# A change to a kernel

A Trainium2 kernel in raw Bass. Each change is traced through the code before it is run; then its result is given, and at the end why.

## The inputs

From the reference program:

~~~python
D_MODEL = 1024
BATCH = 1
SEQ = 256
DEPTH = 2
GRID_W = 64
CTX_LEN = 256
HEAD_DIM = 64
EPS = 1e-6
NEG = -1e30
FOURIER_WIDTH = D_MODEL // 2
FOURIER_GROUPS = 4
FOURIER_GROUP_CH = FOURIER_WIDTH // FOURIER_GROUPS
WIN_Q_HEADS = (D_MODEL // 2) // HEAD_DIM
WIN_KV_HEADS = 2
WIN_RADIUS = 128
WIN_BLOCK = 128
EV_IN_WIDTH = FOURIER_WIDTH + (WIN_Q_HEADS + 2 * WIN_KV_HEADS) * HEAD_DIM
EV_OUT_WIDTH = FOURIER_WIDTH + WIN_Q_HEADS * HEAD_DIM
NA_HEADS = D_MODEL // HEAD_DIM
NA_KH = 8
NA_KW = 16
ROPE_THETA = 10000.0
ROPE_FREQS = HEAD_DIM // 4
D_FF = ((8 * D_MODEL // 3 + 255) // 256) * 256
N_EVEN = (DEPTH + 1) // 2
N_ODD = DEPTH // 2
DEPTH_2 = 1
N_META = 16
D_HY = 512
HY_GROUPS = 8
HY_SHORT = 3
HY_EMB = 33
HY_BANDS = (HY_EMB - 1) // 2
HY_FFN = 64
HY_TARGET = 1e-2
HY_DECAY_HI = 0.3
HY_DECAY_LO = 1.5
D_RG = 1024
RG_HEADS = 8
RG_HEAD_DIM = D_RG // RG_HEADS
RG_CONV = 4
RG_C = 8.0
PEER_HEADS = 8
N_KEYS = 128
N_EXPERTS = N_KEYS * N_KEYS
D_KEY = 256
def setup_inputs(seed=0):
    out = dict(first_inputs(seed))
    for name, value in second_inputs(seed + 1).items():
        if name != "x":
            out[name + "_2"] = value
    return out
def setup_inputs(seed=0):
    import zlib
    import numpy as np
    out = dict(_drawn_inputs(seed))
    spreads = {}
    factors = {'norm1_g': 5.924,
     'norm2_g': 3.662,
     'ev_q_norm': 8.0,
     'ev_k_norm': 8.0,
     'ev_sink': 8.0,
     'od_q_norm': 8.0,
     'od_k_norm': 8.0,
     'od_rel_bias': 8.0,
     'g_final_2': 24.985,
     'b_gate_2': 54.832,
     'hy_freq_2': 37.477,
     'rg_gate_b_2': 200.0,
     'g_ffn_2': 200.0,
     'meta_2': 8.0,
     'g_mix_2': 8.0,
     'hy_conv_b_2': 8.0,
     'hy_w1_2': 2.699,
     'hy_b1_2': 2.699,
     'hy_w2_2': 2.814,
     'hy_b2_2': 3.702,
     'hy_w3_2': 2.704,
     'hy_b3_2': 3.581,
     'rg_conv_b_2': 64.0,
     'rg_gate_w_2': 18.192,
     'rg_lambda_2': 60.672}
    for name, (base, spread) in spreads.items():
        noise = np.random.default_rng([zlib.crc32(name.encode()), seed]).standard_normal(out[name].shape)
        drawn = base * np.exp(spread * noise) if base else spread * noise
        out[name] = __import__('jax').numpy.asarray(drawn.astype(out[name].dtype))
    for name, factor in factors.items():
        out[name] = (out[name] * factor).astype(out[name].dtype)
    return out
~~~

## The kernel

This version passes the check below. Parts that the changes do not touch are left out, as marked.

~~~python
from contextlib import ExitStack
import numpy as np
import concourse.bass as bass
from concourse import mybir
F32 = mybir.dt.float32
F32R = mybir.dt.float32r
U32 = mybir.dt.uint32
ALU = mybir.AluOpType
ACT = mybir.ActivationFunctionType
AX = mybir.AxisListType.X
P = 128
D = 1024
DC = D // P
L = 256
# ... lines 15 to 23 left out
LT = META + L
# ... lines 25 to 47 left out
SLOT = {}
# ... lines 49 to 55 left out
ORD = {}
# ... lines 57 to 157 left out
def build(nc, t, out):
    with ExitStack() as ctx:
# ... lines 160 to 165 left out
        with nc.sbuf_tensor("residual_place", [P, H0], F32):
            with nc.sbuf_tensor("act_parts", [P, 2 * DC * T], F32R) as act_parts:
# ... lines 168 to 180 left out
        with nc.sbuf_tensor("mixer_rows_place", [P, NP0], F32):
            with nc.sbuf_tensor("n0_parts", [P, 2 * DC * LT], F32R) as n0_parts:
# ... lines 183 to 192 left out
        n2_parts = ctx.enter_context(nc.sbuf_tensor("n2_parts", [P, 2 * DC * L], F32R))
        w_parts = ctx.enter_context(nc.sbuf_tensor("w_parts", [P, PARTS * 2 * 1024], F32R))
        a_parts = ctx.enter_context(nc.sbuf_tensor("a_parts", [P, 3 * 2 * L], F32R))
        fin = act_parts[:, :].rearrange("p (h c n) -> p h c n", h=2, c=DC)
# ... lines 197 to 203 left out
        n0p = n0_parts[:, :].rearrange("p (h c n) -> p h c n", h=2, c=DC)
        MG = merge_rows[:, :].rearrange("p (c n) -> p c n", c=DC)
        n2p = n2_parts[:, :].rearrange("p (h c n) -> p h c n", h=2, c=DC)
# ... lines 207 to 337 left out
        fin_hi = sem("input_high_parts")
# ... lines 339 to 344 left out
        parts_begun = sem("expert_blocks_begun")
# ... lines 346 to 366 left out
        TERMS = ((0, 0), (0, 1), (1, 0))
# ... lines 368 to 452 left out
        def _(pe):
# ... lines 454 to 461 left out
            def project(name, count, rhs, w, start=0, until=None, normed_by=None):
                s0, n0 = SLOT[name], TILE[name]
                def tile(j, i=None):
                    wb = weights(s0 + j, i)
                    o = bank_of(n0 + j, i)
                    for k in range(DC):
                        if j == 0 and normed_by is not None:
                            pe.wait_ge(normed, DC * normed_by + k + 1)
                        mm = pe.matmul(o[:, 0:w], wb[:, k, :], rhs[:, k, :], start=(k == 0), stop=(k == DC - 1))
# ... lines 471 to 487 left out
            def packed(name, tiles, chunks, rhs, w):
                for m in range(tiles):
                    o = bank_of(TILE[name] + m)
                    for k in range(chunks):
                        b = m * chunks + k
                        if b % 8 == 0:
                            wb = weights(SLOT[name] + b // 8)
                        mm = pe.matmul(o[:, 0:w], wb[:, b % 8, :], rhs(m, k), start=(k == 0), stop=(k == chunks - 1))
# ... lines 496 to 498 left out
            def ada(phase, name, b, row, first, last):
                wb = weights(SLOT[name] + b).rearrange("p k m -> p (k m)")
                k = b % DC
                for half in range(2):
                    strip = 32 * ada_strip(k, half)
                    mm = pe.matmul(bank[ADA_BANKS[phase][half]][strip:strip + 32, :],
                                   cond[:, k, 10 - 2 * row:42 - 2 * row], wb[:, half * 512:(half + 1) * 512],
# ... lines 506 to 608 left out
            def v_by_token(h):
                for tt, b in enumerate(VBANKS[h]):
                    if b < LB:
                        pe.wait_ge(tile_free, max(n for n in range(TILE["od_in"] + 16) if n % LB == b) + 1)
                    elif h == 1:
                        pe.wait_ge(vt_copied, 1 + VBANKS[0].index(b) + 1)
                for kb in range(4):
                    wb = split_block(ORD["od_in"] + 16 + 4 * h + kb).rearrange("p h (a k) m -> p h a (k m)", a=2)
                    for kk in range(2):
                        c = 2 * kb + kk
                        for tt, b in enumerate(VBANKS[h]):
                            for n, (hw, hx) in enumerate(TERMS):
                                mm = pe.matmul(bank[b][:, :], fin[:, hx, c, tt * P:(tt + 1) * P], wb[:, hw, kk, :],
                                               start=(c == 0 and n == 0), stop=(c == DC - 1 and n == 2))
                                if kk == 0 and tt == 0 and n == 0:
                                    mm.then_inc(parts_begun, 1)
                            if c == DC - 1:
                                mm.then_inc(v_rows, 1)
                    if h == 0 and kb == 0:
                        qk_sum(1, 15)
            def attention(l):
                pr = projections[l]
                us = pairs(l)
                u0 = l * PAIRS
                if l == 0:
                    pe.wait_ge(qk_ready, 1)
                else:
                    pe.wait_ge(qk_normed, QKN[0] + QKN[1])
                pe.wait_ge(vt_copied, [1, 9][l])
                def scores(i):
                    pair, qt = us[i]
                    qc, kc = [(4 + pair, 8), (pair, 8 + pair)][l]
                    n = keys_of(l, qt)
                    for half in range(2):
                        if i >= 1:
                            pe.wait_ge(scores_read, 2 * (u0 + i - 1) + half + 1)
                        pe.matmul(bank[half][:, 0:n], pr[head(half), qc, qt * P:(qt + 1) * P], pr[head(half), kc, T - n:T],
                                  start=True, stop=True).then_inc(scores_ready, 1)
                def turn(i):
                    for half in range(2):
                        pe.wait_ge(probs_ready, 2 * (u0 + i) + half + 1)
                        if i >= 1:
                            pe.wait_ge(pt_copied, 2 * (u0 + i - 1) + half + 1)
                        for kt in range(keys_of(l, us[i][1]) // P):
                            mm = pe.transpose(bank[2 + half][:, kt * P:(kt + 1) * P],
                                              att[:, i % 4, half, kt * P:(kt + 1) * P], ident)
                        mm.then_inc(pt_ready, 1)
                def values(i):
                    pair, qt = us[i]
                    pe.wait_ge(pt_copied, 2 * (u0 + i) + 2)
                    if i >= 2:
                        pe.wait_ge(o_copied, u0 + i - 1)
                    n = keys_of(l, qt) // P
                    for kt in range(n):
                        for half in range(2):
                            mm = pe.matmul(bank[4 + i % 2][head(half), 0:P], V[l][:, 4 - n + kt, 0 if l == 0 else pair, head(half)],
                                           att_pt[:, i % 2, half, kt, :], start=(kt == 0), stop=(kt == n - 1))
                    mm.then_inc(o_ready, 1)
                for i in range(PAIRS + 3):
                    if i < PAIRS:
                        scores(i)
                        for f in fill[l][(1 - l) * EARLY:][i * GROUP:(i + 1) * GROUP]:
                            ada(*f)
                    if 0 <= i - 3 < PAIRS:
                        values(i - 3)
                    if 0 <= i - 2 < PAIRS:
                        turn(i - 2)
                pe.wait_ge(o_copied, u0 + PAIRS)
            def split_block(n, i=None, parts=None):
                pe.wait_ge(w_lo, n + 1 if i is None else i * RING + (n + 1))
                return (fwp if parts is None else parts)[n % PARTS].rearrange("p h (k m) -> p h k m", k=DC)
            def split_tile(name, j, w, i=None, k_norm=None):
                wb = split_block(ORD[name] + j, i)
                o = bank_of(TILE[name] + j, i)
                for k in range(DC):
                    if k_norm is not None:
                        pe.wait_ge(normed, DC * k_norm + k + 1)
                    for n, (hw, hx) in enumerate(TERMS):
                        mm = pe.matmul(o[:, 0:w], wb[:, hw, k, :], fin[:, hx, k, 0:w],
                                       start=(k == 0 and n == 0), stop=(k == DC - 1 and n == 2))
                        if k == 0 and n == 0:
                            mm.then_inc(parts_begun, 1)
                mm.then_inc(tile_ready, 1)
            def split_first(name, w, k_norm):
# ... lines 693 to 705 stand in the diff
                name = f"ffn_gu{l}"
                rounds = 2 * FC // RING
                split_first(name, w, 2 * l + 1)
                for j in range(2, RING):
                    split_tile(name, j, w)
                with pe.Fori(1, rounds) as i:
                    for j in range(RING):
                        split_tile(name, j, w, i)
                for j in range(rounds * RING, 2 * FC):
                    split_tile(name, j, w)
            def down(l, w):
                evacuated(pe, f"ffn_gu{l}", 2 * FC - 2)
                name = f"ffn_d{l}"
                for m in range(DC):
                    o = bank_of(TILE[name] + m)
                    for k in range(FC):
                        b = m * FC + k
                        if b % 8 == 0:
                            wb = split_block(ORD[name] + b // 8)
                        if m == 0 and k == FC - 1:
                            evacuated(pe, f"ffn_gu{l}", 2 * FC)
                        for n, (hw, hx) in enumerate(TERMS):
                            mm = pe.matmul(o[:, 0:w], wb[:, hw, b % 8, :], fhid[:, hx, k, 0:w],
                                           start=(k == 0 and n == 0), stop=(k == FC - 1 and n == 2))
                            if b % 8 == 0 and n == 0:
                                mm.then_inc(parts_begun, 1)
                    mm.then_inc(tile_ready, 1)
                if l == 0:
                    norm(2)
                    spread_rstd(2)
            pe.wait_ge(params_in, 32)
            pe.wait_ge(cond_ready, 1)
            for b in range(16):
                ada(0, "ada0a", b, b // DC, b // DC == 0, b // DC == 1)
                if b == 7:
                    norm(0)
                if b == 11:
                    spread_rstd(0)
            first_turn()
            for j in range(10):
                split_tile("ev_in", j, T, k_norm=0 if j == 0 else None)
                if j >= 5:
                    qk_sum(0, j - 5)
            fourier()
            v_turn()
            attention(0)
            pe.wait_ge(four_split, 4)
            for m in range(DC):
                wb = split_block(ORD["ev_out"] + m, None, owp)
                o = bank_of(TILE["ev_out"] + m)
                for c in range(DC):
                    for n, (hw, hx) in enumerate(TERMS):
                        mm = pe.matmul(o[:, 0:T], wb[:, hw, c, :], fin[:, hx, c, :],
                                       start=(c == 0 and n == 0), stop=(c == DC - 1 and n == 2))
                        if c == 0 and n == 0:
                            mm.then_inc(parts_begun, 1)
                mm.then_inc(tile_ready, 1)
                if m == 0:
                    ada_turn(1)
            norm(1)
            spread_rstd(1)
            gate_up(0, T)
            down(0, T)
            split_first("od_in", L, 2)
            for j in range(2, 16):
                split_tile("od_in", j, L if j < 8 else T)
                if j == 2:
                    qk_sum(1, 0)
                qk_sum(1, j - 1)
            for h in range(2):
                v_by_token(h)
            attention(1)
            project_and_sum("od_out", H[:, :, 0:L], L, 3, 2)
            gate_up(1, L)
            down(1, L)
            norm(4)
            spread_rstd(4)
            z = view(FILT0, LT, parts=EMB)
            w1 = view(FILT0 + LT, HF, parts=EMB)
            w2 = view(FILT0 + LT + HF, HF, parts=HF)
            w3 = view(FILT0 + LT + 2 * HF, 2 * HY, parts=HF + 1)
            hid = view(HID0, 4, LT)
            fcos, fsin = view(FCOS0, 3, FQ), view(FSIN0, 3, FQ)
            ut, ks = view(UT0, 3, HY), view(KS0, 2, 3, HY)
            def rg_gates(d):
                pe.wait_ge(xc_ready, d + 1)
                name = f"rg_gate{d}"
                for m in range(16):
                    o = bank_of(TILE[name] + m)
                    if m % 8 == 0:
                        wb = weights(SLOT[name] + m // 8)
                    xc = view(XC0, RC, LT)[:, m % 8, :]
                    for h in range(2):
                        a, b = h * LT // 2, (h + 1) * LT // 2
                        mm = pe.matmul(o[:, a:b], wb[:, m % 8, :], xc[:, a:b], start=True, stop=True)
                        if h == 0 and m % 8 == 0:
                            mm.then_inc(blocks_used, 1)
                    mm.then_inc(tile_ready, 1)
            def dft(n):
                kind, f = n // 3, n % 3
                src = [ut, ut, ks[:, 0], ks[:, 1]][kind]
                table = [fcos, fsin][kind % 2]
                k = (n - 6) % 12
                if k >= 2:
                    pe.wait_ge(dft_copied, k - 1)
                for tt in range(3):
                    mm = pe.matmul(bank[4 + k % 2][:, :], table[0:TTW[tt], tt, f * P:(f + 1) * P],
                                   src[0:TTW[tt], tt, :], start=(tt == 0), stop=(tt == 2))
                mm.then_inc(dft_ready, 1)
            def mix_first():
# ... lines 816 to 828 stand in the diff
                for name, j in MIX[a:b]:
                    wb = split_block(ORD[name] + j, None, mwp)
                    o = bank_of(TILE[name] + j)
                    for k in range(DC):
                        for n, (hw, hx) in enumerate(TERMS):
                            mm = pe.matmul(o[:, 0:LT], wb[:, hw, k, :], n0p[:, hx, k, :],
                                           start=(k == 0 and n == 0), stop=(k == DC - 1 and n == 2))
                            if k == 0 and n == 0:
                                mm.then_inc(parts_begun, 1)
                    mm.then_inc(tile_ready, 1)
            mix_first()
            mix(2, 16)
            rg_gates(0)
            pe.wait_ge(hyena_in, 16 * 7)
            pe.matmul(bank[3][0:HF, 0:LT], w1, z, start=True, stop=True).then_inc(hid_ready, 1)
            mix(16, 24)
            pe.wait_ge(hid_sin, 1)
            pe.matmul(bank[4][0:HF, 0:LT], w2, hid[0:HF, 0, :], start=True, stop=True).then_inc(hid_ready, 1)
            mix(24, 28)
            pe.wait_ge(hid_sin, 2)
            pe.wait_ge(bias_row, 1)
            for n in range(6):
                tt = n // 2
                if n >= 2:
                    pe.wait_ge(filt_read, n - 1)
                pe.matmul(bank[6 + n % 2][0:TTW[tt], :], hid[0:HF + 1, 2, tt * P:tt * P + TTW[tt]],
                          w3[:, (n % 2) * HY:(n % 2 + 1) * HY], start=True, stop=True).then_inc(filt_ready, 1)
                mix(28 + n, 29 + n)
            rg_gates(1)
            mix(34, 38)
            pe.wait_ge(filt_sums, 1)
            for n in range(6, 12):
                dft(n)
            mix(38, 44)
            pe.wait_ge(yr_ready, 1)
            rg = view(HFW0, RC, LT)[:, :, META:LT]
            project("rg_out", 8, rg, L, until=4)
            pe.wait_ge(vx_ready, 1)
            vx = view(VX0, HC, LT)
            for tt in range(3):
                if tt >= 1:
                    pe.wait_ge(ut_copied, tt)
                for c in range(HC):
                    mm = pe.transpose(bank[6 + tt % 2][0:TTW[tt], c * P:(c + 1) * P],
                                      vx[:, c, tt * P:tt * P + TTW[tt]], ident)
                mm.then_inc(ut_ready, 1)
            pe.wait_ge(ut_copied, 3)
            for n in range(6):
                dft(n)
            project("rg_out", 8, rg, L, start=4)
            pe.wait_ge(inverse_in, 32)
            pe.wait_ge(spec_ready, 1)
            yf = view(YF0, 2, 3, HY)
            inv = [view(ICOS0, 3, LT), view(ISIN0, 3, LT)]
            for c in range(HC):
                for n in range(6):
                    part, f = n // 3, n % 3
                    mm = pe.matmul(bank[4 + c][:, 0:LT], yf[:, part, f, c * P:(c + 1) * P], inv[part][:, f, :],
                                   start=(n == 0), stop=(n == 5))
                mm.then_inc(conv_ready, 1)
            pe.wait_ge(hyena_done, 1)
            yh = view(N0, HC, LT)
            packed("hy_out", DC, HC, lambda m, k: yh[:, k, META:LT], L)
            pe.wait_ge(merged, 1)
            project_and_sum("w_out2", MG, L, 5)
            q, kt_ = view(Q0, 16, L), view(KEYT0, 16, KEYS)
            def key_scores(g):
                evacuated(pe, "wq", 4 * g + 4)
                pe.wait_ge(keys_in, 16)
                for tt in range(QT):
                    n = QT * g + tt
                    if n >= 2:
                        pe.wait_ge(ks_copied, n - 1)
                    for j in range(4):
                        mm = pe.matmul(bank[4 + n % 2][:, j * KEYS:(j + 1) * KEYS], q[:, 4 * g + j, tt * P:(tt + 1) * P],
                                       kt_[:, 4 * g + j, :], start=True, stop=True)
                    mm.then_inc(ks_ready, 1)
            def query_first():
# ... lines 907 to 919 stand in the diff
                wb = split_block(ORD[name] + j, None, query_parts[name])
                o = bank_of(TILE[name] + j)
                for k in range(DC):
                    for n, (hw, hx) in enumerate(TERMS):
                        mm = pe.matmul(o[:, 0:L], wb[:, hw, k, :], n2p[:, hx, k, :],
                                       start=(k == 0 and n == 0), stop=(k == DC - 1 and n == 2))
                        if k == 0 and n == 0:
                            mm.then_inc(parts_begun, 1)
                mm.then_inc(tile_ready, 1)
            query_first()
            for j in range(2, 16):
                query_tile("wq", j)
                if j % 4 == 0 and j >= 4:
                    key_scores(j // 4 - 1)
            key_scores(3)
            for e in range(AHEAD):
                query_tile("peer0", e)
            evacuated(pe, "peer0", AHEAD)
            pe.wait_ge(picks_ready, 1)
            for n, at in enumerate((E1F0, E2F0, GV0)):
                for tt in range(QT):
                    mm = pe.transpose(bank[n][:, tt * P:(tt + 1) * P], view(at, QT, P)[:, tt, :], ident)
                mm.then_inc(picks_t, 1)
            pe.wait_ge(picks_copied, 3)
            one1, one2 = view(OH10, 16, P), second_rows[:, :].rearrange("p (j n) -> p j n", j=16)
            def gate_tokens(i=None):
                def at(v, per):
                    return v if i is None else i * per + v
                for h in range(2):
                    pe.wait_ge(oh1, at((h + 1) * OWN1, 2 * OWN1))
                    pe.wait_ge(oh2, at(h + 1, 2))
                    if i is not None:
                        pe.wait_ge(gate_copied, at(h - 1, 2))
                    for j in range(8):
                        if j == OWN1:
                            pe.wait_ge(oh1_act, at(h + 1, 2))
                        if j == OWNP:
                            pe.wait_ge(oh1_pool, at(h + 1, 2))
                        mm = pe.matmul(twins[h][:, j * P:(j + 1) * P], one1[:, 8 * h + j, :], one2[:, 8 * h + j, :],
                                       start=True, stop=True)
                    mm.then_inc(gate_psum, 1)
            gate_tokens()
            with pe.Fori(1, L // 16) as i:
                gate_tokens(i)
            acc = [bank[4 + n] for n in range(4)]
            for n in range(4):
                for j in range(4):
                    c, tt = (n % 2) * 4 + j, n // 2
                    mm = pe.matmul(acc[n][:, j * P:(j + 1) * P], HR[:, c, META + tt * P:META + (tt + 1) * P], ident,
                                   start=(j == 0), stop=False, skip_group_check=True)
            mm.then_inc(seeded, 1)
            pe.wait_ge(gate_copied, L // 8)
            B = ORD["peer"]
            def up(e, b, i=None):
                pe.wait_ge(w_lo, B + b + 1 if i is None else i * RING + (B + b + 1))
                w = wp[(B + b) % PARTS].rearrange("p h (k m) -> p h k m", k=DC)
                for k in range(DC):
                    for n, (hw, hx) in enumerate(TERMS):
                        mm = pe.matmul(bank[e % 3][:, 0:L], w[:, hw, k, :], n2p[:, hx, k, :],
                                       start=(k == 0 and n == 0), stop=(k == DC - 1 and n == 2))
                        if k == 0 and n == 0:
                            mm.then_inc(parts_begun, 1)
                mm.then_inc(eu_ready, 1)
            def spread(e, b, i=None, last=False):
                pe.wait_ge(ea_ready, e + 1 if i is None else i * 3 + (e + 1))
                pe.wait_ge(w_lo, B + b + 1 if i is None else i * RING + (B + b + 1))
                for n in range(4):
                    for m, (ha, hw) in enumerate(TERMS):
                        mm = pe.matmul(acc[n][:, :], ap_[:, e % 3, ha, (n // 2) * P:(n // 2 + 1) * P],
                                       wp[(B + b) % PARTS][:, hw, (n % 2) * 512:(n % 2 + 1) * 512], start=False,
                                       stop=(last and m == 2), skip_group_check=True)
                        if n == 0 and m == 0:
                            mm.then_inc(parts_begun, 1)
                    if last:
                        mm.then_inc(acc_ready, 1)
                if not last:
                    mm.then_inc(ev_used, 1)
            for e in range(AHEAD):
                spread(e, e)
            up(AHEAD, AHEAD)
# ... lines 1000 to 1011 left out
        def _(act):
# ... lines 1013 to 1031 left out
            def norm(k):
# ... lines 1033 to 1047 left out
                for c in range(DC):
                    act.wait_ge(scaled_ready, DC * k + c + 1)
                    if k >= 4:
                        act.activation([n0p, n2p][k - 4][:, 0, c, :], d["out"][:, c, :], ACT.Copy).then_inc(fin_hi, 1)
# ... lines 1052 to 1054 left out
                    for a, b, s in halves(d["n"]):
                        shift = MOD[:, d["layer"], 24 * d["which"] + c, s:s + 1]
                        if k == 0:
                            last = act.activation(fin[:, 0, c, a:b], raw[:, c, a:b], ACT.Identity, bias=shift,
                                                  scale=GA[:, 0, 0, c, s:s + 1])
                            continue
                        last = act.activation(fin[:, 0, c, a:b], raw[:, c, a:b], ACT.Identity, bias=shift)
                    last.then_inc(fin_hi, 1)
# ... lines 1063 to 1090 left out
            def v_rows_out(h):
                for tt, b in enumerate(VBANKS[h]):
# ... lines 1093 to 1118 left out
            def high(name, b, i=None, parts=None, begun=True):
# ... lines 1120 to 1122 left out
                if n >= PARTS and begun:
                    act.wait_ge(parts_begun, n - PARTS + 2 if i is None else i * RING + (n - PARTS + 2))
# ... lines 1125 to 1330 left out
            for n, at in enumerate((E1T0, E2T0, GT0)):
# ... lines 1332 to 1401 left out
        def _(dve):
# ... lines 1403 to 1423 left out
            def first_norm():
# ... lines 1425 to 1434 left out
                def low_part(c):
                    dve.wait_ge(fin_hi, c + 1)
                    dve.wait_ge(full_ready, c + 1)
                    tt_(fin[:, 1, c, :], full[:, c, :], fin[:, 0, c, :].bitcast(F32), ALU.subtract).then_inc(normed, 1)
# ... lines 1439 to 1459 left out
            def norm(k):
# ... lines 1461 to 1473 left out
                def low_part(c):
                    dve.wait_ge(fin_hi, DC * k + c + 1)
                    if k >= 4:
                        x = [n0p, n2p][k - 4]
                        tt_(x[:, 1, c, :], d["out"][:, c, :], x[:, 0, c, :].bitcast(F32), ALU.subtract).then_inc(normed, 1)
                        return
                    for a, b, s in halves(n):
                        last = stt(fin[:, 1, c, a:b], raw[:, c, a:b], shift(c, s),
                                   fin[:, 0, c, a:b].bitcast(F32), ALU.add, ALU.subtract)
# ... lines 1483 to 1500 left out
            def qk_norm(l):
# ... lines 1502 to 1507 left out
                for j, (c, w, g, sq_at, r_at) in enumerate(CHUNKS[l]):
# ... lines 1509 to 1521 left out
                for j, (c, w, g, sq_at, r_at) in enumerate(CHUNKS[0]):
# ... lines 1523 to 1528 left out
            def attention(l):
# ... lines 1530 to 1534 left out
                for i in range(PAIRS + 3):
# ... lines 1536 to 1566 left out
                    if 0 <= j < PAIRS:
                        pair, qt = us[j]
                        dve.wait_ge(o_ready, u0 + j + 1)
                        if l == 0:
                            o = bank[4 + j % 2][:, 0:P]
                            hi, lo = (fin[:, h, MIXC[0] + pair, qt * P:(qt + 1) * P] for h in range(2))
# ... lines 1573 to 1880 left out
            for g in range(PH // 2):
# ... lines 1882 to 1904 left out
                for half, (rank, dst) in enumerate(((CHF0, E1F0), (CLF0, E2F0))):
# ... lines 1906 to 2007 left out
        def _(pool):
# ... lines 2009 to 2022 left out
            def attention(l):
                for i, (pair, qt) in enumerate(pairs(l)):
                    if l == 0 and 4 <= i < 8:
                        c = i - 4
                        pool.wait_ge(f2_copied, 8)
                        pool.tensor_copy(fin[:, 0, c, :], FOUR[:, c, :]).then_inc(four_hi, 1)
                        pool.wait_ge(four_hi, c + 1)
                        pool.tensor_tensor(fin[:, 1, c, :], FOUR[:, c, :], fin[:, 0, c, :].bitcast(F32),
# ... lines 2031 to 2081 left out
            def stage(slot, j, i=None):
                w = 8 - OWNP
                for n, at in enumerate((E1T0, GT0)):
# ... lines 2085 to 2252 left out
~~~

## The check

Each version is built for the chip and then run in the instruction-level simulator with its race detector on. The run must end, and the outputs must be finite and agree with the reference within bounds. A version can fail by a data race, a semaphore race, a deadlock, NaN or inf, wrong values, a read of memory that it has not written, or a refusal by the build. The simulator fills memory that was never written with NaN and refuses most reads of bytes that still belong to an earlier tile. The race detector takes semaphore waits and drains, with what follows from them, as order. Queue order serves between TensorE's matmuls and transposes, except in the row-tile case below; on another engine it does not order a compute instruction's write after an earlier compute instruction's read, whatever the distance. It also counts as data races, when nothing orders them, two engines on one PSUM bank and 32-partition quadrant, reads included; two matmuls from different row tiles of one tiling mode into one bank and quadrant; and two Pool instructions in which different Q7 cores both read or both write the same 16 partitions, the cores being counted from each operand's start partition. A wait on an engine's compute instruction covers its earlier compute instructions. Most reads of SBUF or PSUM bytes last written under another tensor's name are refused, padding included.

## Change 1, to the kernel above

~~~diff
--- before.py
+++ after.py
@@ -693,13 +693,19 @@
                 wb = [split_block(ORD[name] + j) for j in range(2)]
                 o = [bank_of(TILE[name] + j) for j in range(2)]
                 for k in range(DC):
+                    pe.wait_ge(fin_hi, DC * k_norm + k + 1)
+                    hx = 0
+                    for j in range(2):
+                        for hw in range(2):
+                            mm = pe.matmul(o[j][:, 0:w], wb[j][:, hw, k, :], fin[:, hx, k, 0:w],
+                                           start=(k == 0 and hw == 0), stop=False)
+                            if (j, k, hw) == (0, 0, 0):
+                                mm.then_inc(parts_begun, 1)
                     pe.wait_ge(normed, DC * k_norm + k + 1)
+                    hw, hx = 0, 1
                     for j in range(2):
-                        for n, (hw, hx) in enumerate(TERMS):
-                            mm = pe.matmul(o[j][:, 0:w], wb[j][:, hw, k, :], fin[:, hx, k, 0:w],
-                                           start=(k == 0 and n == 0), stop=(k == DC - 1 and n == 2))
-                            if n == 0 and (j, k) in ((0, 0), (1, DC - 1)):
-                                mm.then_inc(parts_begun, 1)
+                        mm = pe.matmul(o[j][:, 0:w], wb[j][:, hw, k, :], fin[:, hx, k, 0:w],
+                                       start=False, stop=(k == DC - 1))
                         if k == DC - 1:
                             mm.then_inc(tile_ready, 1)
             def gate_up(l, w):
@@ -816,13 +822,19 @@
                 wb = [split_block(ORD["w_in2a"] + j, None, mwp) for j in range(2)]
                 o = [bank_of(TILE["w_in2a"] + j) for j in range(2)]
                 for k in range(DC):
+                    pe.wait_ge(fin_hi, DC * 4 + k + 1)
+                    hx = 0
+                    for j in range(2):
+                        for hw in range(2):
+                            mm = pe.matmul(o[j][:, 0:LT], wb[j][:, hw, k, :], n0p[:, hx, k, :],
+                                           start=(k == 0 and hw == 0), stop=False)
+                            if (j, k, hw) == (0, 0, 0):
+                                mm.then_inc(parts_begun, 1)
                     pe.wait_ge(normed, DC * 4 + k + 1)
+                    hw, hx = 0, 1
                     for j in range(2):
-                        for n, (hw, hx) in enumerate(TERMS):
-                            mm = pe.matmul(o[j][:, 0:LT], wb[j][:, hw, k, :], n0p[:, hx, k, :],
-                                           start=(k == 0 and n == 0), stop=(k == DC - 1 and n == 2))
-                            if n == 0 and (j, k) in ((0, 0), (1, DC - 1)):
-                                mm.then_inc(parts_begun, 1)
+                        mm = pe.matmul(o[j][:, 0:LT], wb[j][:, hw, k, :], n0p[:, hx, k, :],
+                                       start=False, stop=(k == DC - 1))
                         if k == DC - 1:
                             mm.then_inc(tile_ready, 1)
             def mix(a, b):
@@ -907,13 +919,19 @@
                 wb = [split_block(ORD["wq"] + j, None, query_parts["wq"]) for j in range(2)]
                 o = [bank_of(TILE["wq"] + j) for j in range(2)]
                 for k in range(DC):
+                    pe.wait_ge(fin_hi, DC * 5 + k + 1)
+                    hx = 0
+                    for j in range(2):
+                        for hw in range(2):
+                            mm = pe.matmul(o[j][:, 0:L], wb[j][:, hw, k, :], n2p[:, hx, k, :],
+                                           start=(k == 0 and hw == 0), stop=False)
+                            if (j, k, hw) == (0, 0, 0):
+                                mm.then_inc(parts_begun, 1)
                     pe.wait_ge(normed, DC * 5 + k + 1)
+                    hw, hx = 0, 1
                     for j in range(2):
-                        for n, (hw, hx) in enumerate(TERMS):
-                            mm = pe.matmul(o[j][:, 0:L], wb[j][:, hw, k, :], n2p[:, hx, k, :],
-                                           start=(k == 0 and n == 0), stop=(k == DC - 1 and n == 2))
-                            if n == 0 and (j, k) in ((0, 0), (1, DC - 1)):
-                                mm.then_inc(parts_begun, 1)
+                        mm = pe.matmul(o[j][:, 0:L], wb[j][:, hw, k, :], n2p[:, hx, k, :],
+                                       start=False, stop=(k == DC - 1))
                         if k == DC - 1:
                             mm.then_inc(tile_ready, 1)
             def query_tile(name, j):
~~~

### Trace

1. Hunks.
   - Hunk 1, `split_first` (used by `gate_up(0)`, `od_in`, `gate_up(1)`): adds a wait on `fin_hi`, issues the two terms that read `fin[:, 0]` before the wait on `normed`, and the `fin[:, 1]` term after it. It touches two PSUM banks `o[0]`, `o[1]`, weight blocks `wb[0]`, `wb[1]`, and `parts_begun`.
   - Hunk 2, `mix_first`: the same reordering with `n0p`, `mwp`, norm 4.
   - Hunk 3, `query_first`: the same with `n2p`, `query_parts["wq"]`, norm 5.
   - In all three, the increment condition goes from `(j, k) in ((0, 0), (1, DC - 1))` with `n == 0` to `(j, k, hw) == (0, 0, 0)`.

2. Are the three products the same? `TERMS` is (hw, hx) = (0,0), (0,1), (1,0). The new code issues (0,0) and (1,0) with `hx = 0`, then (0,1) with `hw, hx = 0, 1`. At k=0 that is two matmuls for j=0, two for j=1, then one each. For k=7 the same holds. Each bank receives 24 matmuls, as before. Only summation order changes.

3. Are the accumulation flags sound? `start=(k == 0 and hw == 0)` is true once per bank, on that bank's first matmul. `stop` is true only on the last, `hx = 1` at k=7. The groups for j=0 and j=1 are open together, but `bank_of` is called for consecutive tiles and the old code also held both open over all k. Their bodies are left out, but the pair of banks is unchanged. The Trainium skill's PSUM page says a second `first_mm` harms only a group in the same bank and quadrant, and the order of the two starts is still j=0 then j=1.

4. Is the early read of the high half covered? The writer in ACT's `norm(k)` is `act.activation(fin[:, 0, c, a:b], ...)` with `last.then_inc(fin_hi, 1)` once per c, after all halves. For k>=4 it is `act.activation([n0p, n2p][k - 4][:, 0, c, :], ...).then_inc(fin_hi, 1)`. So norm k chunk c raises the count to DC*k + c + 1. DVE's own `low_part` waits use the same numbers: `c + 1` for norm 0 and `DC * k + c + 1` later. For `gate_up(0)`, k_norm=1: waits 9, 10, ..., 16. For `od_in`, norm 2: 17 to 24. For `gate_up(1)`, norm 3: 25 to 32. `mix_first`: 33 to 40. `query_first`: 41 to 48. All are met by ACT increments alone. A wait on ACT's increment covers the high bytes, and PE touches no low bytes before `normed`. PE and DVE then only both read the high half. That suspicion closes on `last.then_inc(fin_hi, 1)`.

5. Is a later rewrite of `fin` still ordered? The PE reads all precede the same `tile_ready` increments at `k == DC - 1`, and those are still attached to the last matmul of each bank. For j=0 it fires after its last matmul, and j=1 likewise. Nothing is lost there.

6. Now `parts_begun`. The consumer in ACT's `high`: `if n >= PARTS and begun: act.wait_ge(parts_begun, n - PARTS + 2 ...)`. Block n takes the slot of block n-PARTS, and may do so once block n-PARTS+1 has begun. This presumes exactly one increment per block. Counting the printed producers:
   - `split_tile`: one per call.
   - `down`: one at each `b % 8 == 0`.
   - `v_by_token`: one per kb.
   - `ev_out`, `mix`, `query_tile`: one per block.
   - `up`, `spread`: one per block.
   - old `split_first`, `mix_first`, `query_first`: two per two blocks, (0,0) for the first block and (1,7) for the second.

   The new three bodies give one per two blocks: (j, k, hw) = (0,0,0) is met once, and no other line of the hunk increments `parts_begun`.

7. Does another line make up for the missing increment? The diff changes no wait, and `for j in range(2, RING): split_tile(name, j, w)` starts from j=2, so block 1 of each such stage stays uncounted. The deficit m is 1 after `gate_up(0)`'s `split_first`, 2 after `od_in`, 3 after `gate_up(1)`, 4 after `mix_first`, 5 after `query_first`. It never falls, as the waits are absolute (`i * RING + ...` in the loops too).

8. Is a deficit merely slower, or fatal? Say PE is about to use block n and has begun blocks 0..n-1. The count is then n - m. PE waits in `split_block`: `pe.wait_ge(w_lo, n + 1)`, which needs block n's staging. ACT's `high` for n needs n - PARTS + 2. So n - m >= n - PARTS + 2, that is PARTS >= m + 2. With m=5 it needs PARTS >= 7. The value of `PARTS` is left out. Running values:
   - PARTS = 2: m=1 already stops, at block 2 of `ffn_gu0`, whose staging waits for block 2 itself.
   - PARTS = 3: m=1 is just enough; with m=2, after `od_in`'s first two blocks, n asks for a count of n-1 while n-2 is the most available.
   - PARTS = 4: stops at `gate_up(1)` at the latest. PARTS = 5: at `mix_first` at the latest. PARTS = 6: at `query_first` at the latest.

   `w_parts` costs PARTS * 2 * 1024 * 4 = 8 KiB each per partition. Seven would be 56 KiB beside `n2_parts` (16 KiB) and the rest; that looks unlikely, though the total cannot be formed.

9. Does staging ahead on ACT make it better? No: ACT and DVE run their programs in order, and `high` calls stand between evacuations and norms. An ACT held at a `parts_begun` wait also holds later evacuations that PE may wait for, which can only bring the stop earlier. For a middle trip of the `Fori` loops the deficit is the same m, since both sides advance by RING.

10. Could the missing increment instead let a slot be overwritten early? Fewer increments make every wait later, never earlier. With the first increment still on block 0, a count of s0+2 is reached only when block s0+2 begins, by which time both blocks are read. No data race arises. The only incrementer of `parts_begun` remains TensorE, in issue order, so no semaphore race either.

11. Weighing: the reordered matmuls, flags and `fin_hi` waits hold. The fault is the lost second increment in five places, a lag that accumulates to 5 against a ring whose slack is PARTS - 2. ACT waits for a count that PE can give only after ACT has staged the block. The forecast is a deadlock, doubtful only if the unseen PARTS is 7 or more.

Verdict before the run: it deadlocks (chance of passing: 4 in 100).

### Result

The version deadlocked.

~~~text
DeadlockException: Deadlock detected!
simulate(): machine quiescent with 61 timeline(s) still parked — deadlock:
  core 0 I-12564: parked on SemWait { wait: SyncWait { sync_type: semaphore, id: 216, ant_name: Some("weight_high_parts"), wait_mode: sem_ge_imm, wait_value: Some(86), wait_reg: None }, receive_overhead_ns: 7 }
  core 0 I-14822: parked on SemWait { wait: SyncWait { sync_type: semaphore, id: 131, ant_name: Some("tile_free"), wait_mode: sem_ge_imm, wait_value: Some(70), wait_reg: None }, receive_overhead_ns: 8 }
  core 0 I-15131: parked on SemWait { wait: SyncWait { sync_type: semaphore, id: 217, ant_name: Some("weight_low_parts"), wait_mode: sem_ge_reg, wait_value: None, wait_reg: Some("SP_tmp_269") }, receive_overhead_ns: 0 }
[cut]
~~~

## Trying a fix

Steps 6 to 8 found it: one `parts_begun` per two blocks. `weight_high_parts` stops at a wait for 86, likely `od_in`'s second block; `split_first` needs both blocks first, so a deficit of 1 suffices. `tile_free` 70 likely follows; the list is cut. All three bodies need their second increment.

~~~diff
--- before.py
+++ after.py
@@ -697,5 +697,5 @@
                     hx = 0
                     for j in range(2):
-                        for hw in range(2):
+                        for hw in range(1 if (j, k) == (1, DC - 1) else 2):
                             mm = pe.matmul(o[j][:, 0:w], wb[j][:, hw, k, :], fin[:, hx, k, 0:w],
                                            start=(k == 0 and hw == 0), stop=False)
@@ -705,4 +705,7 @@
                     hw, hx = 0, 1
                     for j in range(2):
+                        if (j, k) == (1, DC - 1):
+                            pe.matmul(o[j][:, 0:w], wb[j][:, 1, k, :], fin[:, 0, k, 0:w],
+                                      start=False, stop=False).then_inc(parts_begun, 1)
                         mm = pe.matmul(o[j][:, 0:w], wb[j][:, hw, k, :], fin[:, hx, k, 0:w],
                                        start=False, stop=(k == DC - 1))
@@ -826,5 +829,5 @@
                     hx = 0
                     for j in range(2):
-                        for hw in range(2):
+                        for hw in range(1 if (j, k) == (1, DC - 1) else 2):
                             mm = pe.matmul(o[j][:, 0:LT], wb[j][:, hw, k, :], n0p[:, hx, k, :],
                                            start=(k == 0 and hw == 0), stop=False)
@@ -834,4 +837,7 @@
                     hw, hx = 0, 1
                     for j in range(2):
+                        if (j, k) == (1, DC - 1):
+                            pe.matmul(o[j][:, 0:LT], wb[j][:, 1, k, :], n0p[:, 0, k, :],
+                                      start=False, stop=False).then_inc(parts_begun, 1)
                         mm = pe.matmul(o[j][:, 0:LT], wb[j][:, hw, k, :], n0p[:, hx, k, :],
                                        start=False, stop=(k == DC - 1))
@@ -923,5 +929,5 @@
                     hx = 0
                     for j in range(2):
-                        for hw in range(2):
+                        for hw in range(1 if (j, k) == (1, DC - 1) else 2):
                             mm = pe.matmul(o[j][:, 0:L], wb[j][:, hw, k, :], n2p[:, hx, k, :],
                                            start=(k == 0 and hw == 0), stop=False)
@@ -931,4 +937,7 @@
                     hw, hx = 0, 1
                     for j in range(2):
+                        if (j, k) == (1, DC - 1):
+                            pe.matmul(o[j][:, 0:L], wb[j][:, 1, k, :], n2p[:, 0, k, :],
+                                      start=False, stop=False).then_inc(parts_begun, 1)
                         mm = pe.matmul(o[j][:, 0:L], wb[j][:, hw, k, :], n2p[:, hx, k, :],
                                        start=False, stop=(k == DC - 1))
~~~

Each pair again gives two increments. The second sits on a high-half matmul held back behind block 0's last read, so reuse of block 0's slot stays ordered, and `tile_ready` keeps its own matmul. Each bank still receives 24 products, with one start and one stop. The remaining risk is a hazard of the earlier PSUM writes in left-out lines, or a second fault behind the deadlock; both look small. Chance of passing: 90 in 100.

The patched version passed the check.

The pass confirms that the restored increments end the deadlock and that no race appears; the patched version was not run on a chip. The patch cures the fault. It gives up one early high-half matmul per pair, held back until after the last `normed` wait. "a deficit of 1 suffices" is counted here for `PARTS` = 3. That value and the place of the block behind the wait for 86 are guesses at left-out lines. The hunks were not tested singly.

## Why change 1 failed

The rule comes from the code: the absolute waits on `parts_begun` need the count to rise by one per block, and the increment for block 1 must come no earlier than block 0's last read, unless another wait orders the reuse of block 0's slot. Before the change the condition `(j, k) in ((0, 0), (1, DC - 1))` with `n == 0` gave both.

The arithmetic for the pair rests on two unprinted values. If numbering starts at 0, the printed loops give 10 + 8 + 44 + 22 = 84 blocks before `od_in`, whose pair is then 84 and 85. PE has begun 84 blocks but the count is 83. High part 85 needs 87 - PARTS, which is 84 if `PARTS` is 3. ACT therefore waits for PE.

A chip would hang too, since the Trainium skill's page on debugging hangs lists unsatisfiable semaphore waits as a cause.

The trace in hindsight. The forecast of a deadlock was right. Steps 6 and 7 decided it.

Step 8 is false in two places. "PARTS = 3: m=1 is just enough" holds for a single block. A pair starting at n needs the high part of n + 1 first, so a count of n + 3 - PARTS = n, against n - 1 available. It stops at the first pair of `od_in`, not after it. "PARTS = 2: m=1 already stops" blames the deficit, but a pair whose second block's `high` keeps the `parts_begun` wait would need n + 1 with at most n begun, so there even the passing kernel would stop.

Step 8 left PARTS open and guessed that 7 was unlikely. The message fits PARTS = 3.

To carry over. When a matmul loop over several weight blocks is reordered, count the increments per block against the absolute waits that recycle the ring. Include how many blocks the consumer must hold before it begins any.
